# A change to a kernel

A Trainium2 kernel in Tile. Each change is traced through the code before it is run; then its result is given, and at the end why.

## The inputs

From the reference program:

~~~python
D_MODEL = 1024
BATCH = 1
SEQ = 512
DEPTH = 1
MIX_WIDTH = D_MODEL
ATTN_WIDTH = MIX_WIDTH // 2
LRU_WIDTH = MIX_WIDTH - ATTN_WIDTH
DIFF_HEAD_DIM = 64
DIFF_V_DIM = 2 * DIFF_HEAD_DIM
N_DIFF_HEADS = ATTN_WIDTH // DIFF_V_DIM
ROPE_DIM = DIFF_HEAD_DIM // 4
ROPE_THETA = 500000.0
Q_BLOCK = 128
LRU_BLOCKS = 8
LRU_BLOCK_WIDTH = LRU_WIDTH // LRU_BLOCKS
CONV_WIDTH = 4
CONV_PAD = (2, 1)
LRU_C = 8.0
N_DIRS = 2
N_KEYS = 128
N_EXPERTS = N_KEYS * N_KEYS
PEER_HEADS = 8
PEER_TOPK = 16
DIM_KEY = 128
HALF_KEY = DIM_KEY // 2
PEER_BLOCK = 128
PLE_DIM = 256
POS_OFFSET_MAX = 1024
EPS = 1e-6
Q_COLS = N_DIFF_HEADS * 2 * DIFF_HEAD_DIM
K_COLS = N_DIFF_HEADS * 2 * DIFF_HEAD_DIM
V_COLS = N_DIFF_HEADS * DIFF_V_DIM
IN_COLS = Q_COLS + K_COLS + V_COLS + 2 * LRU_WIDTH
kernel_name = "hybrid_diffattn_rglru_peer_encoder"
~~~

The reference program's inputs, by name, type and shape:

~~~text
x: float32 [1, 512, 1024]
p: float32 [1, 1, 512, 256]
positions: int32 [1, 512]
norm_mix_g: float32 [1, 1024]
w_in: float32 [1, 1024, 2560]
lambda_q1: float32 [1, 64]
lambda_k1: float32 [1, 64]
lambda_q2: float32 [1, 64]
lambda_k2: float32 [1, 64]
diff_norm_g: float32 [1, 128]
conv_w: float32 [1, 4, 512]
conv_b: float32 [1, 512]
lru_wa: float32 [1, 2, 8, 64, 64]
lru_ba: float32 [1, 2, 512]
lru_wx: float32 [1, 2, 8, 64, 64]
lru_bx: float32 [1, 2, 512]
lru_lambda: float32 [1, 2, 512]
lru_norm_g: float32 [1, 512]
w_out: float32 [1, 1024, 1024]
norm_ffn_g: float32 [1, 1024]
peer_wq: float32 [1, 1024, 1024]
peer_keys1: float32 [1, 128, 64]
peer_keys2: float32 [1, 128, 64]
peer_u: float32 [1, 16384, 1024]
peer_v: float32 [1, 16384, 1024]
norm_ple_g: float32 [1, 1024]
ple_w_gate: float32 [1, 1024, 1024]
ple_w_proj: float32 [1, 256, 1024]
final_norm_g: float32 [1024]
~~~

## The kernel

This version passes the check below. Parts that the changes do not touch are left out, as marked.

~~~python
import math
from contextlib import ExitStack
import numpy as np
import concourse.bass as bass
import concourse.tile as tile
from concourse import mybir
from concourse.masks import make_identity
from concourse._compat import with_exitstack
F32 = mybir.dt.float32
R = mybir.dt.float32r
BF = mybir.dt.bfloat16
HF = mybir.dt.float16
I32 = mybir.dt.int32
U32 = mybir.dt.uint32
AF = mybir.ActivationFunctionType
ALU = mybir.AluOpType
AX = mybir.AxisListType
PSUM = bass.MemoryType.PSUM
P = 128
D = 1024
DK = D // P
T = 512
NT = T // P
EPS = 1e-6
HEADS = 8
K = 16
ROPE_THETA = 500000.0
LAMBDA_INIT = 0.8 - 0.6 * math.exp(-0.3 * 0)
NEG = -3.0e38
ND_U, ND_V = 3, 3
TB = 16
GBUFS = 4
KEEP = 26
G_SCALE = 2.0 ** 14
RO_AT = [2, 1, 1, 1, 1, 1, 1, 0, 0, 1, 0, 0, 1, 0, 0, 1, 0, 0, 1, 1, 9]
TOP_FIRST, TOP_THEN, MAKE, SIDE_1, SIDE, BG_V, HOT_DVE, PREP, SIDE_2 = 2.2, 1.0, 0.5, 0.6, 1.2, 1.2, 4, 60, 2.1
LAST = 3
N_AT = 15, 17, 17
C_MIX, C_FFN, C_PLE, C_CW, C_CB, C_BA, C_BX, C_LAM, C_LNG, C_DNG = 0, 8, 16, 24, 40, 44, 52, 60, 68, 72
N_VEC = 73
ROW_LEN = [K // (a + 1) for a in range(K)]
ROW_START = [sum(ROW_LEN[:a]) for a in range(K)]
NCAND = sum(ROW_LEN)
@with_exitstack
def trunk(ctx, tc, x, xT, pT, pos, w_lru, w_qkv, w_out, w_q, keys, wab, w_gate, w_proj,
          vec, row, ut, u, v, out, dbg=None):
    nc = tc.nc
    const = ctx.enter_context(tc.tile_pool(name="const", bufs=1, reuse_waits="tile"))
    ident = const.tile([P, P], F32, name="ident")
    make_identity(nc, ident)
    ones = const.tile([P, P], F32, name="ones")
    nc.gpsimd.memset(ones, 1.0)
    vc = const.tile([P, N_VEC], F32, name="vc")
    nc.scalar.dma_start(vc, vec)
    warm = const.tile([P, 1], F32, name="warm")
    nc.scalar.activation(warm, ones[:, 0:1], AF.Sqrt)
    acts = [const.tile([P, 16], F32, name=f"act{i}") for i in range(2)]
    const.tile([P, 8], F32, name="pad")
    dng = const.tile([P, 1], F32, name="dng")
    nc.vector.tensor_scalar(dng, vc[:, C_DNG:C_DNG + 1], 1.0 - LAMBDA_INIT, None, op0=ALU.mult)
    h = const.tile([P, NT, D], F32, name="h")
    rstd = const.tile([P, 4, NT], F32, name="rstd")
    xn = const.tile([P, NT, D], F32, name="xn")
    def col(c):
        return vc[:, c:c + 1]
    def split(src, hi, lo, scale=None):
        nc.scalar.activation(hi, src, AF.Copy, scale=1.0 if scale is None else scale)
        if scale is None:
            return nc.vector.tensor_sub(lo, src, hi.bitcast(F32))
        else:
            return nc.vector.scalar_tensor_tensor(lo, src, scale, hi.bitcast(F32), op0=ALU.mult, op1=ALU.subtract)
    def mm3(ps, lh, ll, rh, rl, first, last):
        nc.tensor.matmul(ps, lhsT=lh, rhs=rh, start=first, stop=False)
        nc.tensor.matmul(ps, lhsT=lh, rhs=rl, start=False, stop=False)
        nc.tensor.matmul(ps, lhsT=ll, rhs=rh, start=False, stop=last)
    def rsqrt_mean(dst, ss, n):
        nc.vector.tensor_scalar(dst, ss, 1.0 / n, EPS, op0=ALU.mult, op1=ALU.add)
        nc.scalar.activation(dst, dst, AF.Sqrt)
        nc.vector.reciprocal(dst, dst)
    def bcast_rows(pool, ps, cols):
        for i, c in enumerate(cols):
            dg = pool.tile([P, P], F32, tag="diag", name="dg", bufs=2)
            nc.vector.tensor_scalar(dg, ident, c, None, op0=ALU.mult)
            nc.tensor.matmul(ps[:, i * P:(i + 1) * P], lhsT=ones, rhs=dg, start=True, stop=True)
    xp = ctx.enter_context(tc.tile_pool(name="xp", bufs=1, reuse_waits="tile"))
    e0 = ExitStack()
    psb = e0.enter_context(tc.tile_pool(name="psb", bufs=1, space=PSUM, reuse_waits="tile"))
    nx = ExitStack()
    def wq_load(hd):
        w = nw.tile([P, DK, P], F32, tag="w", name="w")
        nc.sync.dma_start(w, w_q[hd])
        wh = nw.tile([P, DK, P], R, tag="wh", name="wh")
        wl = nw.tile([P, DK, P], R, tag="wl", name="wl")
        split(w, wh, wl)
        return wh, wl
    def x_norm2(t):
        nc.scalar.activation(xn[:, t, :], h[:, t, :], AF.Square, accum_out=rstd[:, 3, t:t + 1])
        rsqrt_mean(rstd[:, 2, t:t + 1], rstd[:, 3, t:t + 1], D)
        nc.vector.scalar_tensor_tensor(xn[:, t, :], h[:, t, :], rstd[:, 2, t:t + 1], gffn, op0=ALU.mult, op1=ALU.mult)
    def x_turn(t):
        for k2 in range(2):
            pt = psb.tile([P, 4, P], F32, tag="tr", name="pt", bufs=2)
            for k in range(4):
                nc.tensor.transpose(pt[:, k, :], xn[:, t, (4 * k2 + k) * P:(4 * k2 + k + 1) * P], ident)
            split(pt, x2h[:, 4 * k2:4 * k2 + 4, t * P:(t + 1) * P], x2l[:, 4 * k2:4 * k2 + 4, t * P:(t + 1) * P])
    def q_mm(ps, wh, wl, half):
        ts = slice(0, T) if half is None else slice(half * T // 2, (half + 1) * T // 2)
        for k in range(DK):
            mm3(ps[:, ts], wh[:, k, :], wl[:, k, :], x2h[:, k, ts], x2l[:, k, ts], k == 0, k == DK - 1)
    with ExitStack() as st:
        res = st.enter_context(tc.tile_pool(name="res", bufs=1, reuse_waits="tile"))
        wk = st.enter_context(tc.tile_pool(name="wk", bufs=2, reuse_waits="tile"))
        sm_ = ExitStack()
        mm = sm_.enter_context(tc.tile_pool(name="mm", bufs=4, space=PSUM, reuse_waits="tile"))
        qk = xn
        vhl = xp.tile([P, 2, NT, T], R, tag="xa", name="vhl")
        ugz = xp.tile([P, 2, 4, T], F32, tag="xb", name="ugz")
        vh, vl, uc, gz = vhl[:, 0], vhl[:, 1], ugz[:, 0], ugz[:, 1]
        sq8 = res.tile([P, 8], F32, name="sq8")
        res.tile([P, 16], F32, name="pad")
        s1 = ExitStack()
        ga = s1.enter_context(tc.tile_pool(name="ga", bufs=1, reuse_waits="tile"))
        gates_ = [ga.tile([P, 8, T], F32, name="gates0"), xp.tile([P, 8, T], F32, tag="xd", name="gates1")]
        av = xp.tile([P, 8, T], F32, tag="xc", name="av")
        def gate(i):
            return gates_[i // 8][:, i % 8, :]
        sx = ExitStack()
        ra = sx.enter_context(tc.tile_pool(name="ra", bufs=1, side="right", reuse_waits="tile"))
        wr = sx.enter_context(tc.tile_pool(name="wr", bufs=2, side="right", reuse_waits="tile"))
        sg_ = ExitStack()
        wg = sg_.enter_context(tc.tile_pool(name="wg", bufs=2, side="right", reuse_waits="tile"))
        xgh = ra.tile([P, DK, T], R, name="xgh")
        xgl = ra.tile([P, DK, T], R, name="xgl")
        def lru_w(ct):
            w = wr.tile([P, DK, P], F32, tag="w", name="w", bufs=3)
            nc.sync.dma_start(w, w_lru[ct])
            wh = wr.tile([P, DK, P], R, tag="wh", name="wh")
            wl = wr.tile([P, DK, P], R, tag="wl", name="wl")
            split(w, wh, wl)
            return wh, wl
        def x_load(k2):
            xr = wr.tile([P, 2, T], F32, tag="w", name="xr", bufs=3)
            nc.sync.dma_start(xr, xT[2 * k2 * P:2 * (k2 + 1) * P, :].rearrange("(k p) t -> p k t", p=P))
            for kk in range(2):
                k = 2 * k2 + kk
                split(xr[:, kk, :], xgh[:, k, :], xgl[:, k, :], scale=col(C_MIX + k))
# ... lines 147 to 150 left out
        def x_norm():
            for t in range(NT):
                nc.sync.dma_start(h[:, t, :], x[t * P:(t + 1) * P, :])
                nc.scalar.activation(gates_[1][:, 4:6, :].rearrange("p a b -> p (a b)"), h[:, t, :], AF.Square,
                                     accum_out=rstd[:, 3, t:t + 1])
            rsqrt_mean(rstd[:, 0, :], rstd[:, 3, :], D)
        rb = ra.tile([P, T], F32, name="rb")
        sp = res.tile([P, 8], F32, name="sp")
        spz = res.tile([P, 8], F32, name="spz")
        spw = res.tile([P, 8], F32, name="spw")
        ncl = res.tile([P, 2, 8], F32, name="ncl")
        lam = res.tile([P, 4], F32, name="lam")
        sin = res.tile([P, NT, 8], F32, name="sin")
        cos = res.tile([P, NT, 8], F32, name="cos")
        def rates():
# ... lines 166 to 181 left out
            lamv = wk.tile([P, 4, 64], F32, name="lamv", bufs=1)
# ... lines 183 to 189 left out
        def rotary():
            posi = wk.tile([P, NT], I32, name="posi", bufs=1)
            nc.sync.dma_start(posi, pos)
            posf = wk.tile([P, NT], F32, name="posf", bufs=1)
            nc.vector.tensor_copy(posf, posi)
            invf = wk.tile([P, 8], F32, name="invf", bufs=1)
            for i in range(8):
                nc.gpsimd.memset(invf[:, i:i + 1], float(np.float32(ROPE_THETA ** (-2.0 * i / 16.0))))
            ang = wk.tile([P, NT, 8], F32, name="ang", bufs=1)
            nc.vector.tensor_tensor(ang, posf[:, :, None].to_broadcast([P, NT, 8]),
                                    invf[:, None, :].to_broadcast([P, NT, 8]), op=ALU.mult)
            rnd = wk.tile([P, NT, 8], F32, name="rnd", bufs=1)
# ... lines 202 to 216 left out
        for ct in range(8):
# ... lines 218 to 222 left out
            ps = mm.tile([P, T], F32, tag="mm", name="ps")
            for k in range(DK):
                mm3(ps, wh[:, k, :], wl[:, k, :], xgh[:, k, :], xgl[:, k, :], k == 0, k == DK - 1)
            if ct == 0:
                psr = psb.tile([P, T], F32, tag="tr", name="psr", bufs=2)
                bcast_rows(wk, psr, [rstd[:, 0, t:t + 1] for t in range(NT)])
                nc.scalar.copy(rb, psr)
            if ct < 4:
                wa = wg.tile([P, 4, P], F32, tag="wa", name="wa")
                nc.sync.dma_start(wa, wab[ct])
                wah = wg.tile([P, 4, P], R, tag="wah", name="wah")
                wal = wg.tile([P, 4, P], R, tag="wal", name="wal")
                split(wa, wah, wal)
                up = wg.tile([P, T + 64], F32, tag="up", name="up", bufs=1)
# ... lines 237 to 240 left out
                for k in range(1, 4):
                    nc.vector.scalar_tensor_tensor(uc[:, ct, :], up[:, k:k + T], col(C_CW + 4 * k + ct),
                                                   uc[:, ct, :], op0=ALU.mult, op1=ALU.add)
                uh = wg.tile([P, T], R, tag="uh", name="uh", bufs=1)
                ul = wg.tile([P, T], R, tag="ul", name="ul", bufs=1)
                split(uc[:, ct, :], uh, ul)
                for da in range(4):
                    i = da * 4 + ct
                    psg = psb.tile([P, T], F32, tag=("ro", "po")[da % 2], name="psg", bufs=1)
                    mm3(psg, wah[:, da, :], wal[:, da, :], uh, ul, True, True)
                    bias = (C_BA, C_BX)[da % 2] + (da // 2) * 4 + ct
                    nc.scalar.activation(gate(i), psg, AF.Sigmoid, bias=col(bias))
            else:
                nc.vector.tensor_mul(gz[:, ct - 4, :], ps, rb)
                if ct == 5:
# ... lines 256 to 259 left out
        def recurrence():
# ... lines 261 to 263 left out
            for dc in range(8):
# ... lines 265 to 267 left out
                tmp = wk.tile([P, T], F32, tag="tmp", name="tmp")
                nc.vector.tensor_mul(tmp, av[:, dc, :], av[:, dc, :])
                nc.vector.scalar_tensor_tensor(gate(i), tmp, 1.0, gate(i), op0=ALU.add, op1=ALU.mult)
                nc.vector.tensor_mul(gate(i + 4), gate(i + 4), uc[:, dc % 4, :])
                yield
            for dc in range(8):
# ... lines 274 to 277 left out
                if dc >= 4:
                    a_, b_, o_ = a_[:, ::-1], b_[:, ::-1], o_[:, ::-1]
                nc.vector.tensor_tensor_scan(o_, a_, b_, 0.0, op0=ALU.mult, op1=ALU.add)
                yield
            for ct in range(4):
# ... lines 283 to 286 left out
        def wo_load(k):
            if 4 <= k < 6:
                woh, wol = wo2[:, k - 4, 0, :], wo2[:, k - 4, 1, :]
            else:
                woh = wo.tile([P, D], R, tag="woh", name="woh", bufs=4)
                wol = wo.tile([P, D], R, tag="wol", name="wol", bufs=4)
            w = wo.tile([P, D], F32, tag="w", name="w", bufs=2)
            nc.sync.dma_start(w, w_out[k * P:(k + 1) * P, :])
            split(w, woh, wol)
            return woh, wol
        def rec_out():
# ... lines 298 to 300 left out
            psq = psb.tile([P, T], F32, tag="ro", name="psq", bufs=1)
# ... lines 302 to 312 left out
            for t in range(NT):
                tt = slice(t * P, (t + 1) * P)
                for n in range(2):
                    ns = slice(n * T, (n + 1) * T)
                    pso = psb.tile([P, T], F32, tag="ro", name="psb", bufs=1)
                    for k in range(4):
                        mm3(pso, rech[:, k, tt], recl[:, k, tt], wr_[k][0][:, ns], wr_[k][1][:, ns], k == 0, k == 3)
                        if k == 1:
                            yield
                    nc.vector.scalar_tensor_tensor(h[:, t, ns], pso, rstd[:, 1, t:t + 1], h[:, t, ns],
                                                   op0=ALU.mult, op1=ALU.add)
                    yield
        sg_.close()
        rg = recurrence()
        for blk in range(3):
            accs = []
            for t in range(NT):
                pst = mm.tile([P, T], F32, tag="mm", name="pst")
                accs.append(pst)
            for k2 in range(4):
                w2 = wr.tile([P, 2, T], F32, tag="w", name="w2", bufs=3)
                nc.sync.dma_start(w2, w_qkv[blk, :, 2 * k2:2 * k2 + 2, :])
                wh2 = wr.tile([P, 2, T], R, tag="wh", name="wh2")
                wl2 = wr.tile([P, 2, T], R, tag="wl", name="wl2")
                split(w2, wh2, wl2)
                for kk in range(2):
                    k = 2 * k2 + kk
                    for t in range(NT):
                        mm3(accs[t], xgh[:, k, t * P:(t + 1) * P], xgl[:, k, t * P:(t + 1) * P],
                            wh2[:, kk, :], wl2[:, kk, :], k == 0, k == DK - 1)
                for _ in range(2 if blk < 2 else 99):
                    next(rg, None)
                if blk == 2 and k2 == 0:
                    s1.close()
                    rec = xp.tile([P, 2, 4, T], R, tag="xc", name="rec")
                    wo2 = xp.tile([P, 2, 2, D], R, tag="xd", name="wo2")
                    rech, recl = rec[:, 0], rec[:, 1]
                    wo = st.enter_context(tc.tile_pool(name="wo", bufs=1, reuse_waits="tile"))
# ... lines 351 to 354 left out
            for t in range(NT):
                rs = rstd[:, 0, t:t + 1]
                if blk < 2:
                    nc.scalar.activation(qk[:, t, blk * T:(blk + 1) * T], accs[t], AF.Copy, scale=rs)
                else:
                    split(accs[t], vh[:, t, :], vl[:, t, :], scale=rs)
                if blk == 1:
                    g = qk[:, t, :].rearrange("p (g d) -> p g d", d=64)
                    x1, x2 = g[:, :, 0:8], g[:, :, 8:16]
                    cb = cos[:, t, None, :].to_broadcast([P, 16, 8])
                    sb = sin[:, t, None, :].to_broadcast([P, 16, 8])
                    rt = wk.tile([P, 4, 16, 8], F32, tag="tmp", name="rt")
                    nc.vector.tensor_mul(rt[:, 0], x1, cb)
# ... lines 368 to 374 left out
        mm = st.enter_context(tc.tile_pool(name="mm2", bufs=1, space=PSUM, reuse_waits="tile"))
        at = st.enter_context(tc.tile_pool(name="at", bufs=2, reuse_waits="tile"))
        sw = ExitStack()
        aw = sw.enter_context(tc.tile_pool(name="aw", bufs=2, side="right", reuse_waits="tile"))
        rd = res.tile([P, 4 * NT], F32, name="rd")
        s1 = res.tile([P, 4 * NT], F32, name="s1")
        hq, wT = {}, {}
        def heads(hd):
            qkh = aw.tile([P, 2, T], R, tag="qkh", name="qkh")
            qkl = aw.tile([P, 2, T], R, tag="qkl", name="qkl")
            for s in range(2):
                pt = psb.tile([P, T], F32, tag="tr", name="pt", bufs=2)
                g = s * 4 + hd
                for t in range(NT):
                    nc.tensor.transpose(pt[:, t * P:(t + 1) * P], qk[:, t, g * P:(g + 1) * P], ident)
                split(pt, qkh[:, s, :], qkl[:, s, :])
            hq[hd] = qkh, qkl
        def scores(i):
            hd, qt = divmod(i, NT)
            qkh, qkl = hq[hd]
            sm = aw.tile([P, 8], F32, tag="sm", name="sm", bufs=4)
            ps = mm.tile([P, 2, T], F32, tag="ss", name="ps", bufs=2)
            qs = slice(qt * P, (qt + 1) * P)
            for m in range(2):
                r0, r1 = m * 64, m * 64 + 64
                mm3(ps[:, m, :], qkh[r0:r1, 0, qs], qkl[r0:r1, 0, qs], qkh[r0:r1, 1, :], qkl[r0:r1, 1, :],
                    True, True)
            nc.vector.reduce_max(sm[:, 0:2], ps, axis=AX.X)
            nc.vector.tensor_scalar(sm[:, 2:4], sm[:, 0:2], -0.125, None, op0=ALU.mult)
            return sm, ps
        def exps(i, sm, ps):
            pe = aw.tile([P, 2, T], F32, tag="pe", name="pe", bufs=3)
            for m in range(2):
                nc.scalar.activation(pe[:, m, :], ps[:, m, :], AF.Exp, scale=0.125, bias=sm[:, 2 + m:3 + m],
                                     accum_out=s1[:, i:i + 1] if m == 0 else sm[:, 4:5])
            return sm, pe
        def combine(i, sm, pe):
            nc.vector.reciprocal(sm[:, 5:6], sm[:, 4:5])
            nc.vector.tensor_scalar(sm[:, 6:7], s1[:, i:i + 1], sm[:, 5:6], lam[:, 2:3], op0=ALU.mult, op1=ALU.mult)
            nc.vector.scalar_tensor_tensor(pe[:, 0, :], pe[:, 1, :], sm[:, 6:7], pe[:, 0, :],
                                           op0=ALU.mult, op1=ALU.add)
        def turn(i, pe):
            hd, qt = divmod(i, NT)
            if qt == 0:
                wTl = at.tile([P, NT, T], R, tag="wTl", name="wTl")
                wTh = at.tile([P, NT, T], R, tag="wTh", name="wTh")
                wT[hd] = wTh, wTl
            wTh, wTl = wT[hd]
            pw = psb.tile([P, NT, P], F32, tag="tr", name="pw", bufs=2)
            for kt in range(NT):
                nc.tensor.transpose(pw[:, kt, :], pe[:, 0, kt * P:(kt + 1) * P], ident)
            split(pw, wTh[:, :, qt * P:(qt + 1) * P], wTl[:, :, qt * P:(qt + 1) * P])
        oT, osq = uc, gz
        def values(hd):
            wTh, wTl = wT[hd]
            pso = psb.tile([P, T], F32, tag="po", name="pso", bufs=1)
            hs = slice(hd * P, (hd + 1) * P)
            for kt in range(NT):
                mm3(pso, vh[:, kt, hs], vl[:, kt, hs], wTh[:, kt, :], wTl[:, kt, :], kt == 0, kt == NT - 1)
            nc.scalar.activation(osq[:, hd % 2, :], pso, AF.Square)
            nc.scalar.activation(oT[:, hd, :], pso, AF.Copy, scale=dng)
        def squares(hd):
            pq = psb.tile([P, NT, 2], F32, tag="po", name="pq", bufs=1)
            for t in range(NT):
                nc.tensor.matmul(pq[:, t, :], lhsT=osq[:, hd % 2, t * P:(t + 1) * P], rhs=ones[:, 0:2],
                                 start=True, stop=True)
            nc.vector.tensor_copy(rd[:, NT * hd:NT * hd + NT], pq[:, :, 0])
        def norms(h0, h1):
            c = slice(NT * h0, NT * h1)
            nc.vector.scalar_tensor_tensor(s1[:, c], s1[:, c], EPS, s1[:, c], op0=ALU.mult, op1=ALU.mult)
            nc.vector.scalar_tensor_tensor(rd[:, c], rd[:, c], 1.0 / P, s1[:, c], op0=ALU.mult, op1=ALU.add)
            nc.scalar.activation(rd[:, c], rd[:, c], AF.Sqrt)
            nc.vector.reciprocal(rd[:, c], rd[:, c])
        def normed(hd):
            pb = psb.tile([P, T], F32, tag="tr", name="pb", bufs=2)
            bcast_rows(wk, pb, [rd[:, NT * hd + t:NT * hd + t + 1] for t in range(NT)])
            nc.vector.tensor_mul(oT[:, hd, :], oT[:, hd, :], pb)
            split(oT[:, hd, :], atth[:, hd, :], attl[:, hd, :])
        NI = HEADS // 2 * NT
        sc_, pe_, wa_ = {}, {}, []
        for i in range(-3, NI + 2):
            if i % NT == 1 and i + 3 < NI:
                heads((i + 3) // NT)
            if 0 <= i + 2 < NI:
# ... lines 459 to 465 left out
            if 0 <= i - 1 < NI:
                turn(i - 1, pe_[i - 1][1])
            if i >= 5 and i % NT == 1:
                values((i - 5) // NT)
            if i >= 5 and i % NT == 2:
                squares((i - 5) // NT)
            if i in (9, 11):
                wa_.append(wo_load(len(wa_)))
            if i == N_AT[0]:
                norms(0, 3)
            for hd in range(2):
                if i == N_AT[1 + hd]:
                    if not hd:
                        attl = at.tile([P, NT, T], R, tag="wTl", name="attl")
                        atth = at.tile([P, NT, T], R, tag="wTh", name="atth")
                    normed(hd)
        sw.close()
        nw = nx.enter_context(tc.tile_pool(name="nw", bufs=2, side="right", reuse_waits="tile"))
        gffn = nw.tile([P, D], F32, name="gffn", bufs=1)
        nc.sync.dma_start(gffn, row[:, 256:256 + D].to_broadcast([P, D]))
        for _ in ro:
            pass
# ... lines 488 to 493 left out
        def att_out(t, psa, ks):
            tt = slice(t * P, (t + 1) * P)
            for n in range(2):
                ns = slice(n * T, (n + 1) * T)
                for k in ks:
                    mm3(psa[n], atth[:, k, tt], attl[:, k, tt], wa_[k][0][:, ns], wa_[k][1][:, ns], k == 0, k == 3)
        def att_bank():
            ps = mm.tile([P, 2, T], F32, tag="ss", name="psa", bufs=2)
            return [ps[:, 0, :], ps[:, 1, :]]
# ... lines 503 to 505 left out
        banks.append([psb.tile([P, T], F32, tag=g, name="psa", bufs=1) for g in ("ro", "po")])
        wq = [wq_load(hd) for hd in range(2)]
        x2h = xp.tile([P, DK, T], R, tag="xa", name="x2h")
        x2l = xp.tile([P, DK, T], R, tag="xb", name="x2l")
        for t in range(NT):
            if t == 3:
                banks.append(att_bank())
            att_out(t, banks[t], (2, 3) if t < 2 else (0, 1, 2, 3))
            for n in range(2):
                ns = slice(n * T, (n + 1) * T)
                nc.vector.tensor_add(h[:, t, ns], h[:, t, ns], banks[t][n])
            if t:
                x_norm2(t - 1)
# ... lines 519 to 522 left out
        for hd in range(2):
            pq.append(psb.tile([P, T], F32, tag=("ro", "po")[hd], name="ps"))
            q_mm(pq[hd], *wq[hd], 0)
        x_turn(2)
        x_turn(3)
    if dbg is not None and "h1" in dbg:
        for t in range(NT):
            nc.sync.dma_start(dbg["h1"][t * P:(t + 1) * P, :], h[:, t, :])
        if "stop" in dbg:
            return
    up = ctx.enter_context(tc.tile_pool(name="up", bufs=3, reuse_waits="tile"))
    peer = ctx.enter_context(tc.tile_pool(name="peer", bufs=1, reuse_waits="tile"))
    dram = ctx.enter_context(tc.tile_pool(name="dram", bufs=1, space=bass.MemoryType.DRAM))
    NU, NV = ND_U * P, ND_V * P
    NTB = NV // TB
    gd = dram.tile([NTB, P, P * TB], F32, name="gd")
    ld = dram.tile([P, P, NU], F32, name="ld")
    qidx = peer.tile([P, NT - ND_U, P], I32, name="qidx")
    qidxv = peer.tile([P, NT - ND_V, P], I32, name="qidxv")
    qg = peer.tile([P, NT, P], F32, name="qg")
    gx = ctx.enter_context(ExitStack())
    gp = gx.enter_context(tc.tile_pool(name="gp", bufs=GBUFS, reuse_waits="tile"))
    pss = ctx.enter_context(ExitStack())
    psu = pss.enter_context(tc.tile_pool(name="psu", bufs=2, space=PSUM, side="right", reuse_waits="tile"))
    def row_load(src):
        r = up.tile([P, D], F32, tag="r", name="r", bufs=3)
        nc.sync.dma_start(r, src)
        rh = up.tile([P, D], R, tag="rh", name="rh", bufs=3)
        rl = up.tile([P, D], R, tag="rl", name="rl", bufs=3)
        pace.append(split(r, rh, rl))
        return rh, rl
    def u_mm(rh, rl, lg):
        psl = psu.tile([P, NU], F32, tag="psl", name="psl")
        for k in range(DK):
            ks = slice(k * P, (k + 1) * P)
            mm3(psl, rh[:, ks], rl[:, ks], x2h[:, k, 0:NU], x2l[:, k, 0:NU], k == 0, k == DK - 1)
        nc.scalar.activation(lg, psl, AF.Gelu_apprx_tanh)
    bp = e0.enter_context(tc.tile_pool(name="bp", bufs=1, reuse_waits="tile"))
    qh = xp.tile([P, HEADS, T], R, tag="xc", name="qh")
    ql = xp.tile([P, HEADS, T], R, tag="xd", name="ql")
    iota = bp.tile([P, P], F32, name="iota")
    nc.gpsimd.iota(iota, pattern=[[1, P]], base=0, channel_multiplier=0, allow_small_or_imprecise_dtypes=True)
    iota2 = bp.tile([P, P, 2], HF, name="iota2")
    nc.vector.tensor_copy(iota2, iota[:, :, None].to_broadcast([P, P, 2]))
    nums = bp.tile([P, K, K], HF, name="nums")
    nc.vector.tensor_copy(nums, iota[:, 0:K, None].to_broadcast([P, K, K]))
    starts = bp.tile([P, K, K], HF, name="starts")
    dstart = bp.tile([P, K, K], HF, name="dstart")
    for a in range(K):
        nc.gpsimd.memset(starts[:, a, :], float(ROW_START[a]))
        nc.gpsimd.memset(dstart[:, a, :], float(ROW_START[a] - (ROW_START[a - 1] if a else 0)))
    kh = bp.tile([P, 2 * P], R, name="kh")
    kl = bp.tile([P, 2 * P], R, name="kl")
    pgp = e0.enter_context(tc.tile_pool(name="pgp", bufs=2, space=PSUM, reuse_waits="tile"))
    kr = nw.tile([P, 2 * P], F32, name="kr", bufs=1)
    nc.sync.dma_start(kr, keys)
    split(kr, kh, kl)
    def topk(t, res):
        tt = slice(t * P, (t + 1) * P)
        v12 = bp.tile([P, 2, HEADS, K], F32, tag="v12", name="v12", bufs=1)
        i12 = bp.tile([P, 2, HEADS, K], U32, tag="i12", name="i12", bufs=1)
        for hd in range(HEADS):
            pk = psb.tile([P, 2, P], F32, tag="tr", name="pk", bufs=2)
            mm3(pk, qh[:, hd, tt], ql[:, hd, tt], kh, kl, True, True)
            sc = bp.tile([P, 2, P], F32, tag="sc", name="sc", bufs=2)
# ... lines 588 to 597 left out
        cand = bw.tile([P, HEADS, NCAND], F32, tag="cand", name="cand", bufs=1)
        a = 0
        while a < K:
            b = a + 1
            while b < K and ROW_LEN[b] == ROW_LEN[a]:
                b += 1
            n, ln = b - a, ROW_LEN[a]
            dst = cand[:, :, ROW_START[a]:ROW_START[a] + n * ln]
            if n > 1:
                dst = dst.rearrange("p h (n l) -> p h n l", l=ln)
                nc.vector.tensor_tensor(dst, v12[:, 0, :, a:b, None].to_broadcast([P, HEADS, n, ln]),
                                        v12[:, 1, :, None, 0:ln].to_broadcast([P, HEADS, n, ln]), op=ALU.add)
            else:
                nc.vector.tensor_tensor(dst, v12[:, 0, :, a:b].to_broadcast([P, HEADS, ln]),
                                        v12[:, 1, :, 0:ln], op=ALU.add)
            a = b
        yield 1.0
        tv = bw.tile([P, HEADS, K], F32, tag="tv", name="tv", bufs=1)
        tp_ = bw.tile([P, HEADS, K], U32, tag="tp", name="tp_", bufs=1)
# ... lines 617 to 626 left out
        g = qg[:, t, :].rearrange("p (h k) -> p h k", h=HEADS)
        nc.vector.tensor_tensor(g, tv, tv[:, :, 0:1].to_broadcast([P, HEADS, K]), op=ALU.subtract)
        nc.scalar.activation(g, g, AF.Exp)
        gs = bw.tile([P, HEADS, 2], F32, tag="gs", name="gs")
        nc.vector.reduce_sum(gs[:, :, 0:1], g, axis=AX.X)
        nc.vector.reciprocal(gs[:, :, 1:2], gs[:, :, 0:1])
        nc.vector.tensor_tensor(g, g, gs[:, :, 1:2].to_broadcast([P, HEADS, K]), op=ALU.mult)
        yield 0.8
        S4 = [P, HEADS, K, K]
        H3 = [P, HEADS, K]
        tph = bw.tile(H3, HF, tag="tph", name="tph", bufs=1)
        nc.vector.tensor_copy(tph, tp_)
        i1h = bw.tile(H3, HF, tag="i1h", name="i1h", bufs=1)
        nc.vector.tensor_copy(i1h, i12[:, 0])
        i2h = bw.tile(H3, HF, tag="i2h", name="i2h", bufs=1)
        nc.vector.tensor_copy(i2h, i12[:, 1])
        d1 = bw.tile(H3, HF, tag="d1", name="d1", bufs=1)
        nc.vector.tensor_copy(d1[:, :, 0:1], i1h[:, :, 0:1])
        nc.vector.tensor_sub(d1[:, :, 1:K], i1h[:, :, 1:K], i1h[:, :, 0:K - 1])
        ge, pr = (xn[:, i, :].bitcast(HF).rearrange("p (h a b) -> p h a b", h=HEADS, a=K) for i in (1, 2))
        e1 = bw.tile(H3, F32, tag="e1", name="e1")
        e2 = bw.tile(H3, F32, tag="e2", name="e2")
        bq = bw.tile(H3, F32, tag="bq", name="bq", bufs=1)
        bqh = bw.tile(H3, HF, tag="bqh", name="bqh", bufs=1)
        def spread(src):
            m = bw.tile(S4, HF, tag="sp", name="sp", bufs=1)
            nc.scalar.copy(m, src[:, :, :, None].to_broadcast(S4))
            return m
        def total(dst):
            n = K // 2
            while n > 1:
                nc.vector.tensor_add(pr[:, :, 0:n, :], pr[:, :, 0:n, :], pr[:, :, n:2 * n, :])
                n //= 2
            nc.vector.tensor_add(dst, pr[:, :, 0, :], pr[:, :, 1, :])
        def every(m):
            return m[:, None, :, :].to_broadcast(S4)
        m1 = spread(d1)
        nc.vector.tensor_tensor(ge, tph[:, :, None, :].to_broadcast(S4), every(starts), op=ALU.is_ge)
        yield 1.2
        nc.vector.tensor_tensor(pr, ge, m1, op=ALU.mult)
# ... lines 667 to 672 left out
        yield 2.6
        nc.vector.tensor_tensor(ge, bqh[:, :, None, :].to_broadcast(S4), every(nums), op=ALU.is_equal)
        yield 1.2
        nc.vector.tensor_tensor(pr, ge, m2, op=ALU.mult)
# ... lines 677 to 679 left out
        if t >= ND_U:
            nc.vector.scalar_tensor_tensor(bq, e1, 128.0, e2, op0=ALU.mult, op1=ALU.add)
            nc.vector.tensor_copy(qidx[:, t - ND_U, :], bq.rearrange("p h k -> p (h k)"))
        if t >= ND_V:
            nc.vector.scalar_tensor_tensor(bq, e2, 128.0, e1, op0=ALU.mult, op1=ALU.add)
            nc.vector.tensor_copy(qidxv[:, t - ND_V, :], bq.rearrange("p h k -> p (h k)"))
        res.append((f1, f2))
        yield 0.8
    def build(t, f1, f2):
        cols = []
        for i, src in enumerate((f1, f2, qg[:, t, :])):
            pt = psb.tile([P, P], F32, tag="tr", name="ptt", bufs=2)
            nc.tensor.transpose(pt, src, ident)
            sT = bw.tile([P, P], HF, tag=f"sT{i}", name="sT", bufs=1)
            nc.scalar.activation(sT, pt, AF.Copy, scale=G_SCALE if i == 2 else 1.0)
            cols.append(sT)
        gw = bw.tile([P, 2, P], F32, tag="gw", name="gw", bufs=1)
        nc.scalar.copy(gw[:, 0, :], cols[2])
        nc.vector.scalar_tensor_tensor(gw[:, 1, :], pt, G_SCALE, gw[:, 0, :], op0=ALU.mult, op1=ALU.subtract)
        gl = bw.tile([P, P], HF, tag="gl", name="gl", bufs=1)
# ... lines 700 to 702 left out
        def along(c, t0):
            return cols[c][:, t0:t0 + 8].rearrange("p (g i) -> p g i", i=2)[:, :, None, :].to_broadcast(S3)
        def hot(t0):
            o1 = bw.tile(S3, HF, tag="o1", name="o1")
            m2 = bw.tile(S3, HF, tag="m2", name="m2")
            for c, o in enumerate((o1, m2)):
                nc.vector.tensor_tensor(o, iota2[:, None, :, :].to_broadcast(S3), along(c, t0), op=ALU.is_equal)
            o2 = []
            for part in range(2):
                o = m2 if part else bw.tile(S3, HF, tag="o2", name="o2")
                if t0 // 8 % 2 * 2 + part < HOT_DVE:
                    nc.vector.tensor_tensor(o, m2, along(2 + part, t0), op=ALU.mult)
                else:
                    for i in range(8):
                        nc.scalar.activation(o[:, i // 2, :, i % 2], m2[:, i // 2, :, i % 2], AF.Copy,
# ... lines 718 to 722 left out
        for t0 in range(0, P, 8):
            if t0 % TB == 0:
                sg = bw.tile([P, P, TB], F32, tag="sg", name="sg")
# ... lines 726 to 728 left out
            for q in range(0, 8, 4):
                pg = pgp.tile([P, 4, P], F32, tag="pg", name="pg")
# ... lines 731 to 734 left out
                s0 = t0 % TB + q
                nc.scalar.copy(sg[:, :, s0:s0 + 4].rearrange("p j t -> p t j"), pg)
            if (t0 + 8) % TB == 0:
                nc.scalar.dma_start(gd[(t * P + t0) // TB], sg.rearrange("p j t -> p (j t)"))
            yield 1.0
    res = {t: [] for t in range(NT)}
    def tops():
        for t in list(range(NT - 1, ND_V - 1, -1)) + list(range(ND_V)):
            yield from topk(t, res[t])
    tg = tops()
    for hd in range(HEADS):
# ... lines 746 to 750 left out
        else:
            ps = psb.tile([P, T], F32, tag=("ro", "po")[hd % 2], name="ps")
            q_mm(ps, *wq[hd], None)
        split(ps, qh[:, hd, :], ql[:, hd, :])
        for _ in range(2 if hd else 0):
            next(tg)
    nx.close()
    bw = e0.enter_context(tc.tile_pool(name="bw", bufs=2, side="right", reuse_waits="tile"))
    pace, after = [], []
    def behind(ins):
        tc.add_manual_dep(ins.ins, (after or pace)[-1].ins.name,
                          mybir.DependencyInfo(mybir.DependencyClass.NoSync, mybir.DependencyReason.DATA),
                          reason="pace")
    def gather(dst, table, idx):
        g = nc.gpsimd.indirect_dma_start(out=dst, out_offset=None, in_=table,
                                         in_offset=bass.IndirectOffsetOnAxis(ap=idx, axis=0))
        tc.add_manual_dep(g.ins, pace[-1].ins.name,
                          mybir.DependencyInfo(mybir.DependencyClass.Sync, mybir.DependencyReason.DATA), reason="pace")
    def rows(items):
        got = []
        n = 0
        for i, (kind, t, k) in enumerate(items):
            while n < len(items) and n < i + GBUFS - 1:
                kd, tn, kn = items[n]
                if kd != "g":
                    rr = gp.tile([P, D], F32, tag="rr", name="rr")
                    if kd == "u":
                        gather(rr, u, qidx[:, tn - ND_U, kn:kn + 1])
                    else:
                        gather(rr, v, qidxv[:, tn - ND_V, kn:kn + 1])
                    got.append(rr)
                else:
                    got.append(None)
                n += 1
            rr = got[i]
            if kind == "u":
                act = acts[k // 16 % 2]
                behind(nc.vector.tensor_tensor_reduce(xn[:, 0, :], rr, xn[:, t, :], 1.0, 0.0, ALU.mult, ALU.add,
                                                      act[:, k % 16:k % 16 + 1]))
                yield 1.15
            elif kind == "g":
                nc.scalar.activation(act, act, AF.Gelu_apprx_tanh)
                nc.vector.tensor_mul(qg[:, t, k:k + 16], qg[:, t, k:k + 16], act)
            else:
                behind(nc.vector.scalar_tensor_tensor(h[:, t, :], rr, qg[:, t, k:k + 1], h[:, t, :],
                                                      op0=ALU.mult, op1=ALU.add))
                yield 1.15
    def u_items(t):
        return [x_ for c in range(0, P, 16) for x_ in [("u", t, k) for k in range(c, c + 16)] + [("g", t, c)]]
    def uv_items(t):
        r_ = []
        for c in range(0, P + 16, 16):
            if c < P:
                r_ += [("u", t, k) for k in range(c, c + 16)]
            if c:
                r_ += [("v", t, k) for k in range(c - 16, c)]
            if c < P:
                r_ += [("g", t, c)]
        return r_
    def builds():
        for t in range(ND_V):
            while not res[t]:
                yield None
            yield from build(t, *res[t][0])
    def rest():
        for t in range(ND_V, NT):
            while not res[t]:
                yield None
            yield from rows(uv_items(t))
    class Background:
        def __init__(self, gen):
            self.gen, self.debt, self.done = gen, 0.0, False
        def run(self, share):
            self.debt += share
            while self.debt > 0 and not self.done:
                c = next(self.gen, 0)
                if c is None:
                    self.debt = 0
                elif c == 0:
                    self.done = True
                else:
                    self.debt -= c
    top, make, side = Background(tg), Background(builds()), Background(rest())
    JC = 8
    J0 = (P - KEEP) // JC * JC
    order = [(J0 + i) % P for i in range(P)]
    feed = [ut[j].rearrange("p k e -> p (k e)") for j in range(P)] + [v[j * P:(j + 1) * P, :] for j in order]
    ahead = []
    kept = {}
    def advance():
        while feed and len(ahead) < 3:
            ahead.append(row_load(feed.pop(0)))
    def weights(c, part, vp):
        if part == 0:
            gcs.append(vp.tile([P, NTB, JC, TB], F32, tag="gc", name="gc"))
        b0, b1 = part * NTB // JC, (part + 1) * NTB // JC
        j = order[c * JC]
        nc.sync.dma_start(gcs[-1][:, b0:b1], gd[b0:b1, :, j * TB:(j + JC) * TB].rearrange("b p (j t) -> p b j t", t=TB))
    def settle():
        e0.close()
        vp_ = vx.enter_context(tc.tile_pool(name="vp", bufs=2, side="right", reuse_waits="tile"))
        wt_ = wx.enter_context(tc.tile_pool(name="wt", bufs=1, reuse_waits="tile"))
        psv = sv.enter_context(tc.tile_pool(name="psv", bufs=1, space=PSUM, reuse_waits="tile"))
        accs_ = [[psv.tile([P, T], F32, name=f"acc{t}{n}") for n in range(2)] for t in range(ND_V)]
        for part in range(JC):
            weights(0, part, vp_)
        return vp_, wt_, accs_
    vx = ctx.enter_context(ExitStack())
    wx = ctx.enter_context(ExitStack())
    sv = ctx.enter_context(ExitStack())
    vp, gcs = None, []
    for j in range(P):
        advance()
        if j < P - KEEP:
            lg = up.tile([P, NU], F32, tag="lg", name="lg")
        else:
            if j == P - KEEP:
                top.run(1e9)
            i = j - (P - KEEP)
            if i % 10 == 0:
                if i == 20:
                    if vp is None:
                        make.run(1e9)
                        vp, wt, acc = settle()
                    keep = wt.tile([P, 10, NU], F32, tag="wg2", name="keep")
                else:
                    keep = xp.tile([P, 10, NU], F32, tag=("xc", "xd")[i // 10], name="keep")
# ... lines 878 to 881 left out
        first = not res[0]
        top.run(TOP_FIRST if first else TOP_THEN)
        make.run(MAKE)
        if make.done and vp is None:
            vp, wt, acc = settle()
        side.run(SIDE_1 if first else SIDE if not make.done else SIDE_2)
    if vp is None:
        make.run(1e9)
        vp, wt, acc = settle()
    def v_prep(i):
        j = order[i]
        gj = gcs[i // JC][:, :, i % JC, :]
        lg = kept.get(j)
        if lg is None:
            lg = up.tile([P, NU], F32, tag="lg", name="lg")
            nc.sync.dma_start(lg, ld[j])
        if i + JC < P:
            weights(i // JC + 1, i % JC, vp)
        am = vp.tile([P, NTB, TB], F32, tag="am", name="am", bufs=1)
        nc.vector.tensor_mul(am, lg.rearrange("p (b t) -> p b t", t=TB), gj)
        am = am.rearrange("p b t -> p (b t)")
        ah = vp.tile([P, NV], R, tag="ah", name="ah", bufs=LAST)
        al = vp.tile([P, NV], R, tag="al", name="al", bufs=LAST)
        split(am, ah, al)
        return ah, al
    def v_mm(i, t, vh, vl, ah, al):
        tt = slice(t * P, (t + 1) * P)
        for n in range(2):
            ns = slice(n * T, (n + 1) * T)
            mm3(acc[t][n], ah[:, tt], al[:, tt], vh[:, ns], vl[:, ns], i == 0, i == P - 1)
    wg4, pp = [], []
    def late_room():
        wg4.extend([xp.tile([P, 4, D], R, tag="xc", name="wg0"), xp.tile([P, 4, D], R, tag="xd", name="wg1"),
                    wt.tile([P, 4, D], R, tag="wg2", name="wg2"), xp.tile([P, 4, D], R, tag="xb", name="wg3")])
        pp.append(xp.tile([P, NT, D], F32, tag="xa", name="pp"))
    def wg(k, lo, cs=slice(0, D)):
        return wg4[k // 4 + 2 * lo][:, k % 4, cs]
    gple, gfin = xn[:, 1, :], xn[:, 2, :]
    def prepare():
        late_room()
        nc.gpsimd.dma_start(gple, row[:, 256 + D:256 + 2 * D].to_broadcast([P, D]))
        yield 0.6
        nc.gpsimd.dma_start(gfin, row[:, 256 + 2 * D:256 + 3 * D].to_broadcast([P, D]))
        yield 0.6
        for t in range(NT):
            for n in range(2):
                ns = slice(n * T, (n + 1) * T)
                psp = psu.tile([P, T], F32, tag="psl", name="psp")
                ph, pl = wg4[0][:, 0:2, 0:T], wg4[2][:, 0:2, 0:T]
                wph, wpl = wg4[0][:, 2:4, :], wg4[2][:, 2:4, :]
                if t == 0 and n == 0:
                    for k in range(2):
                        w = gp.tile([P, D], F32, tag="rr", name="w")
                        nc.gpsimd.dma_start(w[:, 0:T], pT[k * P:(k + 1) * P, :])
                        split(w[:, 0:T], ph[:, k, :], pl[:, k, :])
                        w = gp.tile([P, D], F32, tag="rr", name="w")
                        nc.gpsimd.dma_start(w, w_proj[k * P:(k + 1) * P, :])
                        split(w, wph[:, k, :], wpl[:, k, :])
                        yield 1.8
                tt = slice(t * P, (t + 1) * P)
                for k in range(2):
                    mm3(psp, ph[:, k, tt], pl[:, k, tt], wph[:, k, ns], wpl[:, k, ns], k == 0, k == 1)
                nc.scalar.copy(pp[0][:, t, ns], psp)
                yield 0.5
        for k in range(DK):
            w = gp.tile([P, D], F32, tag="rr", name="w")
            nc.gpsimd.dma_start(w, w_gate[k * P:(k + 1) * P, :])
            split(w, wg(k, 0), wg(k, 1))
            yield 1.2
    def finish(t, room):
        sm = wt.tile([P, 8], F32, tag="sm", name="sm", bufs=4)
        cuts = [(0, T), (T, D)] if t != NT - 1 else [(0, T), (T, 3 * D // 4), (3 * D // 4, D)]
        x3 = room("x3")
        nc.scalar.activation(x3, h[:, t, :], AF.Square, accum_out=sm[:, 0:1])
        rsqrt_mean(sm[:, 1:2], sm[:, 0:1], D)
        nc.vector.scalar_tensor_tensor(x3, h[:, t, :], sm[:, 1:2], gple, op0=ALU.mult, op1=ALU.mult)
        yield 1.5
        x3h, x3l = room("hl")
        for k2 in range(2):
            pt = room("turn")
            for k in range(4):
                nc.tensor.transpose(pt[:, k, :], x3[:, (4 * k2 + k) * P:(4 * k2 + k + 1) * P], ident)
            last = split(pt, x3h[:, 4 * k2:4 * k2 + 4, :], x3l[:, 4 * k2:4 * k2 + 4, :])
            yield 0.7
        after.append(last)
        sg = room("sg")
        nq = len(cuts)
        for q, (c0, c1) in enumerate(cuts):
            ns = slice(c0, c1)
            psg = room("gate")[:, 0:c1 - c0]
            for k in range(DK):
                mm3(psg, x3h[:, k, :], x3l[:, k, :], wg(k, 0, ns), wg(k, 1, ns), k == 0, k == DK - 1)
            nc.scalar.activation(sg[:, ns], psg, AF.Sigmoid)
            nc.vector.tensor_mul(sg[:, ns], sg[:, ns], pp[0][:, t, ns])
            nc.vector.tensor_add(h[:, t, ns], h[:, t, ns], sg[:, ns])
            if q == nq - 1:
                nc.scalar.activation(sm[:, 0:1], psg[:, 0:1], AF.Sqrt, scale=0.0)
            nc.scalar.activation(sg[:, ns], h[:, t, ns], AF.Square, accum_out=sm[:, 2 + q:3 + q])
            yield 1.2
        if nq > 1:
            nc.vector.reduce_sum(sm[:, 2:3], sm[:, 2:2 + nq], axis=AX.X)
        rsqrt_mean(sm[:, 1:2], sm[:, 2:3], D)
        for ns in (slice(0, T), slice(T, D)):
            nc.vector.scalar_tensor_tensor(sg[:, ns], h[:, t, ns], sm[:, 1:2], gfin[:, ns], op0=ALU.mult, op1=ALU.mult)
            nc.sync.dma_start(out[t * P:(t + 1) * P, ns], sg[:, ns])
        yield 1.5
    gens = {}
    bg = Background(side.gen)
    prep = Background(prepare())
    advance()
    vn = [v_prep(0)]
    for i in range(P - LAST + 1):
        advance()
        if i + 1 < P:
            vn.append(v_prep(i + 1))
        if i == P - LAST:
            break
        rhl, ahl = ahead.pop(0), vn.pop(0)
        for t in range(ND_V):
            v_mm(i, t, *rhl, *ahl)
        if i >= PREP and not prep.done:
            prep.run(BG_V)
        else:
            bg.run(BG_V)
    for i in range(P - LAST + 2, P):
        vn.append(v_prep(i))
    prep.run(1e9)
    def places(t):
        def room(what):
            if what in ("turn", "gate"):
                pool, tag = (psu, "psl") if t >= ND_V or (t == 0 and what == "turn") else (pst, "pt")
                return pool.tile([P, 4, P] if what == "turn" else [P, T], F32, tag=tag, name=what)
            if what == "hl" and t == 0:
                hl = vp.tile([P, 2, DK, P], R, tag="gc", name="hl")
                return hl[:, 0], hl[:, 1]
            if what == "hl":
                two = ((up, "rh"), (up, "rl")) if t < ND_V else ((gp, "rr"), (gp, "rr"))
                return [pool.tile([P, DK, P], R, tag=tag, name=what) for pool, tag in two]
            pool, tag = (gp, "rr") if t >= ND_V else (up, "r" if what == "x3" else ("rh", "rl", "r")[t])
            return pool.tile([P, D], F32, tag=tag, name=what)
        return room
    def go(t, n):
        if t not in gens:
            gens[t] = finish(t, places(t))
        for _ in range(n):
            next(gens[t], None)
    for t in range(ND_V):
        for i in range(P - LAST, P):
            v_mm(i, t, *ahead[i - P + LAST], *vn[i - P + LAST])
        for n in range(2):
            ns = slice(n * T, (n + 1) * T)
            nc.vector.scalar_tensor_tensor(h[:, t, ns], acc[t][n], 1.0 / G_SCALE, h[:, t, ns], op0=ALU.mult, op1=ALU.add)
        if t == 0:
            go(0, 3)
        bg.run(LAST * BG_V / ND_V)
    sv.close()
    pst = ctx.enter_context(tc.tile_pool(name="pst", bufs=6, space=PSUM, reuse_waits="tile"))
# ... lines 1039 to 1048 left out
def layout(i):
    c = np.ascontiguousarray
    def f(name):
        return np.asarray(i[name])
# ... lines 1053 to 1065 left out
    def pc(a):
        return a.reshape(-1, P).T
    vec = np.concatenate([
        pc(f("norm_mix_g")[0]), pc(f("norm_ffn_g")[0]), pc(f("norm_ple_g")[0]),
        pc(f("conv_w")[0]), pc(f("conv_b")[0]), pc(f("lru_ba")[0]), pc(f("lru_bx")[0]),
        pc(f("lru_lambda")[0]), pc(f("lru_norm_g")[0]), pc(f("diff_norm_g")[0])], axis=1)
    row = np.concatenate([f("lambda_q1")[0], f("lambda_k1")[0], f("lambda_q2")[0], f("lambda_k2")[0],
                          f("norm_ffn_g")[0], f("norm_ple_g")[0], f("final_norm_g")])[None]
    return {
# ... lines 1075 to 1086 left out
        "vec": c(vec),
        "row": c(row),
        "ut": c(f("peer_u")[0].reshape(P, P, DK, P).transpose(1, 3, 2, 0)),
        "u": c(f("peer_u")[0]),
        "v": c(f("peer_v")[0].reshape(P, P, D).transpose(1, 0, 2).reshape(P * P, D)),
    }
def kernel(**inputs):
# ... lines 1094 to 1097 left out
    for name, a in layout(inputs).items():
        arrays[f"in_{name}_dram"] = a
        args.append(nc.dram_tensor(f"in_{name}_dram", a.shape, mybir.dt.from_np(a.dtype), kind="ExternalInput").ap())
    args.append(nc.dram_tensor("out_0_dram", (T, D), F32, kind="ExternalOutput").ap())
# ... lines 1102 to 1106 left out
~~~

## The check

Each version is built for the chip and then run in the instruction-level simulator with its race detector on. The run must end, and the outputs must be finite and agree with the reference within bounds. A version can fail by a data race, a semaphore race, a deadlock, NaN or inf, wrong values, a read of memory that it has not written, or a refusal by the build. The simulator fills memory that was never written with NaN and refuses most reads of bytes that still belong to an earlier tile. Tile gives a tile its slot at its first write; tiles of one tag take their slots in the order in which the code first writes them, while other ready work may be reordered; a deadlock over slots is found when the kernel is built.

## Change 1, to the kernel above

~~~diff
--- before.py
+++ after.py
@@ -770,10 +770,15 @@
         got = []
         n = 0
         for i, (kind, t, k) in enumerate(items):
-            while n < len(items) and n < i + GBUFS - 1:
+            extra = [0, 1, 2] if top.done else [0]
+            while n < len(items) and n < i + GBUFS + len(extra) - 1:
                 kd, tn, kn = items[n]
                 if kd != "g":
-                    rr = gp.tile([P, D], F32, tag="rr", name="rr")
+                    turn_ = len(got) % (GBUFS + len(extra)) - GBUFS
+                    if turn_ >= 0:
+                        rr = xn[:, extra[turn_], :]
+                    else:
+                        rr = gp.tile([P, D], F32, tag="rr", name="rr")
                     if kd == "u":
                         gather(rr, u, qidx[:, tn - ND_U, kn:kn + 1])
                     else:
@@ -785,7 +790,7 @@
             rr = got[i]
             if kind == "u":
                 act = acts[k // 16 % 2]
-                behind(nc.vector.tensor_tensor_reduce(xn[:, 0, :], rr, xn[:, t, :], 1.0, 0.0, ALU.mult, ALU.add,
+                behind(nc.vector.tensor_tensor_reduce(rr, rr, xn[:, t, :], 1.0, 0.0, ALU.mult, ALU.add,
                                                       act[:, k % 16:k % 16 + 1]))
                 yield 1.15
             elif kind == "g":
@@ -916,12 +921,13 @@
         pp.append(xp.tile([P, NT, D], F32, tag="xa", name="pp"))
     def wg(k, lo, cs=slice(0, D)):
         return wg4[k // 4 + 2 * lo][:, k % 4, cs]
-    gple, gfin = xn[:, 1, :], xn[:, 2, :]
+    gains = []
+    def load_gains():
+        gains.extend(vp.tile([P, 2, D], F32, tag="gc", name="gains")[:, i, :] for i in range(2))
+        for i in range(2):
+            nc.sync.dma_start(gains[i], row[:, 256 + (i + 1) * D:256 + (i + 2) * D].to_broadcast([P, D]))
     def prepare():
         late_room()
-        nc.gpsimd.dma_start(gple, row[:, 256 + D:256 + 2 * D].to_broadcast([P, D]))
-        yield 0.6
-        nc.gpsimd.dma_start(gfin, row[:, 256 + 2 * D:256 + 3 * D].to_broadcast([P, D]))
         yield 0.6
         for t in range(NT):
             for n in range(2):
@@ -954,7 +960,7 @@
         x3 = room("x3")
         nc.scalar.activation(x3, h[:, t, :], AF.Square, accum_out=sm[:, 0:1])
         rsqrt_mean(sm[:, 1:2], sm[:, 0:1], D)
-        nc.vector.scalar_tensor_tensor(x3, h[:, t, :], sm[:, 1:2], gple, op0=ALU.mult, op1=ALU.mult)
+        nc.vector.scalar_tensor_tensor(x3, h[:, t, :], sm[:, 1:2], gains[0], op0=ALU.mult, op1=ALU.mult)
         yield 1.5
         x3h, x3l = room("hl")
         for k2 in range(2):
@@ -982,7 +988,7 @@
             nc.vector.reduce_sum(sm[:, 2:3], sm[:, 2:2 + nq], axis=AX.X)
         rsqrt_mean(sm[:, 1:2], sm[:, 2:3], D)
         for ns in (slice(0, T), slice(T, D)):
-            nc.vector.scalar_tensor_tensor(sg[:, ns], h[:, t, ns], sm[:, 1:2], gfin[:, ns], op0=ALU.mult, op1=ALU.mult)
+            nc.vector.scalar_tensor_tensor(sg[:, ns], h[:, t, ns], sm[:, 1:2], gains[1][:, ns], op0=ALU.mult, op1=ALU.mult)
             nc.sync.dma_start(out[t * P:(t + 1) * P, ns], sg[:, ns])
         yield 1.5
     gens = {}
@@ -994,6 +1000,8 @@
         advance()
         if i + 1 < P:
             vn.append(v_prep(i + 1))
+        if i == P - JC:
+            load_gains()
         if i == P - LAST:
             break
         rhl, ahl = ahead.pop(0), vn.pop(0)
~~~

### Trace

**Step 1. Hunks in order.**
- `rows`: adds up to three landing places `xn[:, 0..2, :]` beside the four `gp` "rr" slots. The look-ahead becomes `GBUFS + len(extra) - 1`, and a modulus picks the place.
- u item: `tensor_tensor_reduce` writes its product over `rr` instead of `xn[:, 0, :]`.
- `gple`, `gfin` in `xn` are removed. `load_gains` takes `vp` tiles of tag "gc" and loads them on `nc.sync`. `prepare` loses two DMAs and one yield.
- `finish`: reads `gains[0]` and `gains[1]`.
- The v loop calls `load_gains()` at `i == P - JC`, which is 120.

**Step 2. Steady look-ahead, one extra.** Does a gather overwrite a row not yet read? `got` grows for "g" items too, so `len(got)` equals n. The limit is n < i + 4, so item n is emitted before item n-3 is consumed. The last holder of its place is n-5, already consumed. First trip: i = 0 emits 0..3 into gp. At i = 1, item 4 goes to `xn[:, 0]`. At i = 6, item 9 goes there, after 4 was read.

**Step 3. Steady look-ahead, three extras.** The limit is n < i + 6, modulus 7. Item n goes out before n-5 is consumed, and its place was last held by n-7. A window of six holds at most four gp items, which matches `GBUFS`.

**Step 4. The switch between the two.** `extra` is re-evaluated on each trip, and `top.done` turns true while rows of t = 3 are under way, because `tops` yields tile 3 first. At the first trip i with three extras, items i..i+2 sit by modulus 5, and i+3 onward go by modulus 7. Can both choose `xn[:, 0]`? Take m = i = 14 (14 % 5 = 4): q in 17..19 includes 18 (18 % 7 = 4). The gather of 18 is then written in the code before the read of 14, and item 14 would get row 18. For i = 10, m is 10..12, none of residue 4, so nothing collides. About a third of the residues of i modulo 35 collide. The switch index depends on the yields of `topk`, partly left out, so this stays possible and not proven. Extra gp tiles at the switch only wait: their holders' reads do not depend on the new gathers.

**Step 5. `xn` planes 1 and 2.** `ge, pr` of `topk` live there. `top.done` is set only after the generator is exhausted, so every `topk` access is already emitted, and Tile orders a later gather behind it. The u operand `xn[:, t, :]` has t = 3, never an extra.

**Step 6. In-place product.** `rr` as both output and first input has the same start and the same steps, so each element is read at the address where its product goes. The wanted result is the accumulated `act` column. The partial-overlap warning for two-port modes concerns shifted single-source operands. The u row is not read again.

**Step 7. How many tiles does `load_gains` make?** The line is `gains.extend(vp.tile([P, 2, D], F32, tag="gc", name="gains")[:, i, :] for i in range(2))`. The element expression of a generator is evaluated on every trip, and `vp.tile(...)` is inside it. So i = 0 makes tile A and keeps A[:, 0, :]; i = 1 makes tile B and keeps B[:, 1, :]. Each plane read is the one loaded by DMA, so no unwritten bytes are read. Size: 2·1024·4 = 8192 bytes, against 24·8·16·4 = 12288 for a weights tile, so it fits. But A and B are two tiles of a tag with `bufs=2`.

**Step 8. When do A and B get slots?** Weights chunk 15 is first written in `v_prep(112)` and chunk 14 is last read in `v_prep(119)`. At i = 120 `v_prep(121)` has been emitted, so A can take chunk 14's slot. B needs chunk 15's slot, read until `v_prep(127)`. Those preps need `nc.sync.dma_start(lg, ld[j])` on the same queue, but they do not depend on B and are other work that can be placed ahead of it. B therefore gets its slot late, with no cycle here.

**Step 9. Who else wants "gc"?** `places` for t == 0: `hl = vp.tile([P, 2, DK, P], R, tag="gc", name="hl")`. It is the third tile after chunk 15, first written by `split` in `finish(0)`. It must wait until A or B is released. A is last read in `finish(3)`, by `scalar_tensor_tensor(x3, h[:, t, :], sm[:, 1:2], gains[0], ...)`. B is last read at the very end of `finish(3)`. Before the change, `hl` simply took chunk 14's slot.

**Step 10. Can `finish(3)` reach its `gains[0]` read before `finish(0)` writes `hl`?** That read needs `h[:, 3, :]` complete, hence all v items of `rows`. These are issued through `behind`, which adds an edge on `(after or pace)[-1]`. `after` is filled by `after.append(last)`, where `last` is the second split of `finish(0)` into `hl`. Any row emitted after that append waits on `hl`. The cycle is: `hl` write → release of A → `finish(3)` read → `h[:, 3]` → v item → split into `hl`.

**Step 11. Are rows left by then?** 256 rows cost about 1.15 each, 294 in all. In the v loop there are 125 trips at 1.2, less about 15 given to `prep` (its cost is roughly 18), giving about 132. The j loop gives 0.6, then 1.2, then 2.1 per trip, and nothing before tile 3's `topk` ends; the exact sum rests on yields left out. `go(0, 3)` stops at the third yield, so the append comes in lines 1039 to 1048, left out. The choice `after or pace` has an effect only if rows follow that append. If none did, the x3 steps of tiles 1 to 3 could be placed ahead and A freed.

**Step 12. Other places.** `gains` is filled before `go(0, 3)`, the first `finish`. The removed DMAs were on gpsimd and carried no wait of their own. Shapes [P, D] and fp32 operands are legal in SBUF for VectorE.

**Step 13. Weighing.** Two faults stand. The three tiles on two "gc" slots make the first `hl` wait on the last tile's `finish`, and the paced rows appear to close that into a cycle, which the build would meet before any run. The `xn[:, 0]` collision at the switch would give wrong values, depending on an index the printed lines do not fix. The forecast is a deadlock over slots, found when the kernel is built.

Verdict before the run: it deadlocks (chance of passing: 17 in 100).

### Result

The version deadlocked.

~~~text
DeadlockException: Deadlock detected!
Tile hl_14552 (needed by I-14558, InstActivation from kernel.py::67) is waiting for a slot of tag 'gc' of pool 'vp' (bufs=2); all of that tag's slots are held by gains_14333, gains_14334.
Tile rr_14745 (needed by I-14748, InstDMACopy from kernel.py::765) is waiting for a slot of tag 'rr' (without tag= or offset=, a tile's tag is its name) of pool 'gp' (bufs=4); all of that tag's slots are held by rr_14498, rr_14729, rr_14735, rr_14740.
If the tiles on a line above must be live at the same time, raise bufs= for their tag or give some of them another tag.
  line 1110, in kernel: with tile.TileContext(nc) as tc:
~~~

## Trying a fix

Steps 7 to 10: `gains_14333` and `gains_14334` hold both "gc" slots, so `hl_14552` waits and, through `after`, so does `rr_14745`. One shared tile leaves chunk 15's slot for `hl`. Step 4's possible collision is closed by a check of each plane's holder.

~~~diff
--- before.py
+++ after.py
@@ -769,4 +769,5 @@
     def rows(items):
         got = []
+        held = {}
         n = 0
         for i, (kind, t, k) in enumerate(items):
@@ -776,5 +777,6 @@
                 if kd != "g":
                     turn_ = len(got) % (GBUFS + len(extra)) - GBUFS
-                    if turn_ >= 0:
+                    if turn_ >= 0 and held.get(turn_, -1) < i:
+                        held[turn_] = n
                         rr = xn[:, extra[turn_], :]
                     else:
@@ -924,5 +926,6 @@
     gains = []
     def load_gains():
-        gains.extend(vp.tile([P, 2, D], F32, tag="gc", name="gains")[:, i, :] for i in range(2))
+        gt = vp.tile([P, 2, D], F32, tag="gc", name="gains")
+        gains.extend(gt[:, i, :] for i in range(2))
         for i in range(2):
             nc.sync.dma_start(gains[i], row[:, 256 + (i + 1) * D:256 + (i + 2) * D].to_broadcast([P, D]))
~~~

One `gains` tile takes chunk 14's slot. `hl` takes chunk 15's, whose last read is in `v_prep(127)`, needed by tile 0's sums anyway. A plane is reused only after its holder's read is emitted; otherwise a gp tile is taken, which may wait without a cycle. The main risk is the deeper look-ahead holding "rr" slots while `prepare` wants them, or a left-out line using `xn`. A pass is likely. Chance of passing: 83 in 100.

The patched version passed the check.

The pass confirms that one `gains` tile removes the deadlock; the patched version was not run on a chip. It cures the fault and keeps the extra places and the moved loads. The `held` check was not tested alone, so neither its need nor its effect is proven; where it refuses a plane, it gives up that landing place for a gp tile. Another place to mend is the tag: `hl` could take a different one, if space allows.

## Why change 1 failed

Tiles that are live together cannot outnumber the `bufs` of their tag when the release of every tile that holds a slot depends on the tile that waits. The rule comes from `bufs=2` in the "vp" pool and from the `vp.tile(...)` call standing inside a generator expression. Before the change the gains lay in planes 1 and 2 of `xn` and took no slot of "gc", so `hl` waited only for a weights chunk.

On a chip. The build stops while the instructions are being ordered, so no program exists and nothing reaches a chip.

The trace in hindsight. The forecast was right, and by the true cause. Steps 7, 9 and 10 decided it and hold. Step 11 left open whether rows remain after `hl`; the message settles that a gather is among the stuck instructions, with its tile numbered after `hl`. That the consumers of such rows follow `after.append(last)` stays likely, as the later calls lie in left-out lines. Step 5 also leans on `topk`, partly left out. Step 8's placing of the preps is borne out by the message: `gains_14334` holds a slot of "gc", so the reads of chunk 15 had been placed before it. Step 4's collision stays unproven: the failing version was never run past the build, and the patched version carries a check against it, so the pass does not show whether the collision would have occurred.

To carry over. When a change allocates a tile inside a comprehension or generator expression, count how often the allocation runs and set that against `bufs` and every later tile of the tag. Then check whether the holders' last readers depend on the tile that waits.
